# A change to a kernel

A Trainium2 kernel in Tile. Each change is traced through the code before it is run; then its result is given, and at the end why.

## The inputs

From the reference program:

~~~python
D_MODEL = 1024
BATCH = 1
SEQ = 1024
DEPTH = 2
GRID_W = 64
CTX_LEN = 256
HEAD_DIM = 64
BRANCH_W = D_MODEL // 2
MIX_W = 2 * BRANCH_W
NA_HEADS = BRANCH_W // HEAD_DIM
NA_WIN_ROWS = 8
NA_WIN_COLS = 16
GQA_HEADS = BRANCH_W // HEAD_DIM
GQA_KV_HEADS = 2
GQA_GROUP = GQA_HEADS // GQA_KV_HEADS
GQA_KV_W = GQA_KV_HEADS * HEAD_DIM
ROPE_THETA = 10000.0
ROPE_FREQS = HEAD_DIM // 4
Q_BLOCK = 128
RWKV_HEADS = BRANCH_W // HEAD_DIM
DECAY_LORA = 32
ICLR_LORA = 32
HY_WIDTH = BRANCH_W
HY_ORDER = 2
HY_POS_BANDS = 16
HY_POS_DIM = 1 + 2 * HY_POS_BANDS
HY_FILTER_HIDDEN = 64
HY_DECAY_TARGET = 1e-2
HY_FAST_DECAY_PCT = 0.3
HY_SLOW_DECAY_PCT = 1.5
NORM_EPS = 1e-6
RWKV_GN_EPS = 64e-5
N_ATTN_LAYERS = (DEPTH + 1) // 2
N_REC_LAYERS = DEPTH // 2
ATTN_SPLITS = (BRANCH_W, BRANCH_W, BRANCH_W, BRANCH_W, BRANCH_W, GQA_KV_W, GQA_KV_W, BRANCH_W)
ATTN_IN = 6 * BRANCH_W + 2 * GQA_KV_W
RWKV_SHIFT_W = 3 * BRANCH_W + 2 * DECAY_LORA + 2 * ICLR_LORA
~~~

The reference program's inputs, by name, type and shape:

~~~text
x: float32 [1, 1024, 1024]
c: float32 [1, 1024]
ctx: float32 [1, 256, 1024]
c_ctx: float32 [1024]
attn_norm: float32 [1, 1024]
attn_ada_w: float32 [1, 1024, 3072]
attn_ada_b: float32 [1, 3072]
attn_w_in: float32 [1, 1024, 3328]
na_rpb: float32 [1, 8, 15, 31]
gqa_q_gain: float32 [1, 64]
gqa_k_gain: float32 [1, 64]
attn_w_out: float32 [1, 1024, 1024]
rec_norm: float32 [1, 1024]
rec_ada_w: float32 [1, 1024, 3072]
rec_ada_b: float32 [1, 3072]
rec_w_in: float32 [1, 1024, 4224]
rwkv_mu: float32 [1, 1664]
rwkv_w0: float32 [1, 2, 512]
rwkv_w_up: float32 [1, 2, 32, 512]
rwkv_a0: float32 [1, 2, 512]
rwkv_a_up: float32 [1, 2, 32, 512]
rwkv_k_k: float32 [1, 512]
rwkv_k_a: float32 [1, 512]
rwkv_r_k: float32 [1, 8, 64]
rwkv_gn_w: float32 [1, 512]
rwkv_gn_b: float32 [1, 512]
hy_short: float32 [1, 3, 1536]
hy_w1: float32 [1, 33, 64]
hy_b1: float32 [1, 64]
hy_w2: float32 [1, 64, 64]
hy_b2: float32 [1, 64]
hy_w3: float32 [1, 64, 2048]
hy_b3: float32 [1, 2048]
hy_skip: float32 [1, 2, 512]
rec_w_out: float32 [1, 1024, 1024]
final_norm: float32 [1024]
~~~

## The kernel

This version passes the check below. Parts that the changes do not touch are left out, as marked.

~~~python
import math
from contextlib import ExitStack
from itertools import chain
import numpy as np
import concourse.bass as bass
import concourse.tile as tile
from concourse import mybir
F32 = mybir.dt.float32
F32R = mybir.dt.float32r
AF = mybir.ActivationFunctionType
ALU = mybir.AluOpType
AX = mybir.AxisListType
# ... lines 13 to 21 left out
def constants():
# ... lines 23 to 36 left out
    cs, sn = np.cos(ang.astype(np.float64)), np.sin(ang.astype(np.float64))
# ... lines 38 to 74 left out
    fw = np.zeros((128, 2, 4, 2, 2, 256), np.float32)
    iv = np.zeros((128, 2, 4, 2, 256), np.float32)
    for r in range(4):
        ph = np.mod(np.outer(4 * v + r, 2 * k + 1), 4096) * (math.pi / 2048)
        for i, m in enumerate((np.cos(ph), np.sin(ph))):
            hi = r12(m)
            lo = r12(m - hi.astype(np.float64))
# ... lines 82 to 98 left out
    return c
COL0 = (0, 8, 24, 32)
STG, STP = 5, 4
# ... lines 102 to 108 stand in the diff
PLAN = {b: [(b - 29, A4, False)] for b in range(29, 37)}
PLAN[35].append((0, B3, False))
PLAN[36].append((1, B3, False))
PLAN[37] = [(t, (0, 1, 2, 3), True) for t in (6, 7)]
PLAN[38] = [(t, (0, 1, 2, 3), True) for t in (4, 5)]
PLAN[39] = [(t, (0, 1, 2, 3), True) for t in (2, 3)]
PLAN[40] = [(t, (3,), True) for t in (0, 1)]
INVS = (0,2,5)
class Ordered:
    def __init__(self, nc, tc):
        self.pe, self.tc, self.on = nc.tensor, tc, False
    def keep(self, ins):
        if self.on:
            self.tc.keep_in_program_order(ins)
        return ins
    def matmul(self, *args, **kw):
# ... lines 125 to 133 stand in the diff
    def __init__(self, nc, tc, a, stop=None):
        self.nc, self.tc, self.a = Core(nc, tc), tc, a
        self.stop = stop
        self.wo = None
        self.rr = 0
# ... lines 139 to 144 left out
    def split(self, hi, lo, full, hi_eng="s", lo_eng="p"):
        nc = self.nc
        if hi_eng == "s":
            nc.scalar.copy(out=hi, in_=full)
        else:
            nc.vector.tensor_copy(out=hi, in_=full)
        e = nc.gpsimd if lo_eng == "p" else nc.vector
        e.tensor_tensor(out=lo, in0=full, in1=hi.bitcast(F32), op=ALU.subtract)
    def run(self):
        nc, tc, a = self.nc, self.tc, self.a
        with ExitStack() as st:
            self.dram = st.enter_context(tc.tile_pool(name="dram", bufs=1, space=DRAM))
            self.cp = st.enter_context(tc.tile_pool(name="const", bufs=1, reuse_waits="tile"))
            self.ident = self.cp.tile([128, 128], F32, name="ident")
# ... lines 159 to 171 left out
        raw = pool.tile([16, 128], F32, name="condraw", tag="sm", bufs=2)
# ... lines 173 to 176 left out
        ps = pp.tile([128, 512], F32, name="ps_cond", tag="t", bufs=3)
# ... lines 178 to 186 left out
        raw = wp.tile([24, 128], F32, name="ac_raw", tag="sm", bufs=2)
        nc.sync.dma_start(out=raw[0:16, :], in_=b_ap[0, 0:2048].rearrange("(f p) -> f p", p=128))
        nc.sync.dma_start(out=raw[16:24, :], in_=g_ap.rearrange("(f p) -> f p", p=128))
        pt = pp.tile([128, 512], F32, name="ps_ac", tag="t", bufs=3)
# ... lines 191 to 253 left out
        for k, ci, t0, n in cuts:
# ... lines 255 to 258 left out
        lo = xp.tile([128, 2, NT], F32R, name="xlo", tag=f"xl{f0}", bufs=1)
        for k, ci, t0, n in cuts:
# ... lines 261 to 265 left out
        ci = 1 if tt < 2 else 0
# ... lines 267 to 284 left out
    def wplan(self, w_ap, blocks, wp, cols=256):
# ... lines 286 to 292 left out
        w_ap, blocks, wp, raws, _ = self.wq
# ... lines 294 to 300 left out
        w_ap, _, wp, raws, ready = self.wq
# ... lines 302 to 314 left out
    def mm3(self, ps, ahi, alo, bhi, blo, nk=KT):
# ... lines 316 to 322 left out
        hi, lo = w
# ... lines 324 to 329 left out
        (hi, lo), (xhi, xlo) = w, x
        s = slice(tt * 128, (tt + 1) * 128)
        ps = pp.tile([128, 512], F32, name="g_ps", tag="g", bufs=3)
# ... lines 333 to 339 left out
        last = None
# ... lines 341 to 422 left out
            ones2 = gp.tile([128, 128], F32, name="ones2")
# ... lines 424 to 552 left out
    def load_k(self, pool, ks, bufs=4):
# ... lines 554 to 576 left out
        t, steps = (prev["t"], prev["steps"]) if prev else ([], 0)
# ... lines 578 to 584 left out
        for _ in range(steps - 1 if steps > 1 else steps):
# ... lines 586 to 591 left out
        nm = self.pool.tile([128, 1], F32, name="mn", tag="mn", bufs=8)
# ... lines 593 to 595 left out
        ps = self.ap.tile([128, 4, 128], F32, name="pt_ps", tag="t", bufs=2)
# ... lines 597 to 599 left out
    def unit(self, s, v, pt, rs, out, g, steps, after=None):
# ... lines 601 to 744 left out
        bias = []
# ... lines 746 to 751 left out
            b = pool.tile([128, 384], F32, name="bias", tag="bias", bufs=3)
# ... lines 753 to 821 left out
        self.split(mh, ml, m, lo_eng="v")
# ... lines 823 to 826 left out
        for ci, tiles in ((1, range(2)), (0, range(2, 10))):
# ... lines 828 to 891 left out
        raw = wp.tile([128, 128], F32, name="vecraw")
# ... lines 893 to 898 left out
        ps = pp.tile([128, 512], F32, name="ps_vec", tag="n", bufs=2)
        nc.tensor.transpose(ps[:, 0:128], raw, self.ident)
        nc.vector.tensor_copy(out=self.vec, in_=ps[:, 0:128])
    def col(self, n, i=0):
        o = self.vofs[n] + i
        return self.vec[:, o:o + 1]
# ... lines 905 to 1073 left out
    def rw_init(self):
        nc, tc, a = self.nc, self.tc, self.a
        self.fst = ExitStack()
        self.ep = self.fst.enter_context(tc.tile_pool(name="rwe", bufs=SETS[0], side="right", reuse_waits="tile"))
        self.fpst = ExitStack()
        fp = self.fp = self.fpst.enter_context(tc.tile_pool(name="rwf", bufs=2, side="right", reuse_waits="tile"))
        self.pst = ExitStack()
        self.banks = BANKS[0]
        self.rp = self.pst.enter_context(tc.tile_pool(name="rwpa", bufs=1, side="right", space=PSUM, reuse_waits="tile"))
        self.jobs = [(j, d) for j in range(4) for d in range(2)]
        self.seq = [[0, 1, 2, 3, 4], [0, 4, 3, 2, 1]]
        self.fr, self.nf, self.nl, self.inv = {}, 0, 0, []
        C = self.C = {}
# ... lines 1087 to 1090 left out
        C["gm"] = fp.tile([128, 2, 128], F32, name="gm", bufs=1)
        nc.sync.dma_start(out=C["gm"], in_=a["k_gmask"].rearrange("d p k -> p d k"))
        o = self.vofs["rwkv_k_a"]
        C["oka"] = fp.tile([128, 4], F32, name="oka", bufs=1)
        nc.vector.tensor_scalar(out=C["oka"], in0=self.vec[:, o:o + 4], scalar1=-1.0, scalar2=1.0, op0=ALU.mult, op1=ALU.add)
# ... lines 1096 to 1098 left out
    def rw_inv(self, n, first=False):
        while self.inv and n:
            n -= 1
            with self.tc.high_priority(1000) if first else ExitStack():
                if next(self.inv[0], 1):
                    self.inv.pop(0)
    def rw_unit(self, n):
        k, i = divmod(n, 5)
        return k, i, self.seq[self.jobs[k][1]][i]
    def rw_next_load(self):
        n, self.nl = self.nl, self.nl + 1
        k, i, q = self.rw_unit(n)
# ... lines 1111 to 1123 stand in the diff
        if i + 1 in cuts:
# ... lines 1125 to 1137 stand in the diff
        self.ones2 = sp.tile([128, 128], F32, name="ones2k")
        nc.sync.dma_start(out=self.ones2, in_=a["k_ones2"])
        self.e12 = sp.tile([128, 1], F32, name="e12")
# ... lines 1141 to 1178 left out
            x = sp.tile([96, NT], F32R, name="lx", tag="lx", bufs=2)
# ... lines 1180 to 1206 left out
    def rwkv(self):
        nc, tc, a = self.nc, self.tc, self.a
        self.pst.close()
        with ExitStack() as st:
            kp = st.enter_context(tc.tile_pool(name="rwk", bufs=1, reuse_waits="tile"))
            self.banks = BANKS[1]
            self.rp = st.enter_context(tc.tile_pool(name="rwp", bufs=1, space=PSUM, reuse_waits="tile"))
            wp = self.wp = st.enter_context(tc.tile_pool(name="rww", bufs=2, reuse_waits="tile"))
            C = self.C
            C["XT"] = [kp.tile([128, 4, 128], F32, name=f"XT{i}") for i in range(NX)]
            C["LO"] = [[kp.tile([128, 4, 128], F32, name=f"LO{d}{i}") for i in range(2)] for d in range(2)]
            for n, t in enumerate(C["XT"] + C["LO"][0] + C["LO"][1]):
                (nc.gpsimd if n % 2 else nc.vector).memset(t, 0.0)
            for n, sh in (("ident2", [128, 64]), ("ones2", [128, 128])):
                C[n] = kp.tile(sh, F32, name=n)
                nc.sync.dma_start(out=C[n], in_=a["k_" + n])
# ... lines 1223 to 1305 stand in the diff
        nc = self.nc
        Dt = self.ep.tile([128, 22], F32, name="Dt", bufs=4)
        if d == 0:
            nc.vector.memset(Dt[:, 21:22], 1.0)
        lanes = [self.dt([80, 32, 32], f"{x}{k}") for x in ("LD", "XD")]
        return {"j": j, "d": d, "Dt": Dt, "g": {}, "S": None, "lanes": lanes, "k": k}
    def rw_load(self, F, q):
        nc, fp = self.nc, self.fp
        j, d = F["j"], F["d"]
        rows, tok = slice(j * 128, j * 128 + 128), slice(q * 256, q * 256 + 256)
        sg = fp.tile([128, 2, 128], F32, name="sg", bufs=2)
        nc.sync.dma_start(out=sg, in_=self.SG[d][tok, rows].rearrange("(t p) f -> p t f", p=128))
        kkr = fp.tile([128, 3, 256], F32, name="kkr", bufs=2)
        nc.sync.dma_start(out=kkr[:, 1:3], in_=self.KK[rows, q])
        if q > 0:
# ... lines 1321 to 1335 stand in the diff
            for part in range(2):
                nc.tensor.matmul(ps[:, i, :], sgs[:, part, i, :], C["tri"][:, d, :], start=(part == 0), stop=(part == 1))
        E = fp.tile([128, 2, 128], F32, name="E", bufs=1)
        nc.scalar.activation(out=E, in_=ps[:, :, 0:128], func=AF.Exp, scale=-K0)
        AKR = G["AKR"] = wp.tile([128, 2, 2, 128], F32, name="AKR", bufs=bufs)
        if lat:
            nc.scalar.activation(out=AKR, in_=ps.rearrange("p i (a t) -> p i a t", a=2), func=AF.Exp, scale=K0)
        else:
            nc.scalar.activation(out=AKR[:, :, 1, :], in_=ps[:, :, 128:256], func=AF.Exp, scale=K0)
        off = 128 if d == 0 else 191
# ... lines 1346 to 1362 stand in the diff
        nc.vector.tensor_tensor(out=BK.rearrange("p q (a t) -> p q a t", t=64)[:, :, 0::3, :], in0=c2(v3(af)), in1=c2(E),
                                op=ALU.mult)
# ... lines 1365 to 1375 stand in the diff
        BK, AKR = G["BK"], G["AKR"]
        c0 = 0 if q > 0 else 64
        gp = [self.rps([128, 4, 128], "g_ps") for h in range(2)]
        for ci in range(4):
            i, c = divmod(ci, 2)
            zc = slice(64 * c, 64 * c + 64)
            for m in range(2):
                for h in range(2):
                    z, zo, f0 = slice(64 * h, 64 * h + 64), slice(64 * m, 64 * m + 64), 128 * c + 64 * m
# ... lines 1385 to 1391 stand in the diff
        for h in range(2):
            nc.vector.tensor_tensor(out=LG[:, h, :, c0:128], in0=gp[h][:, :, c0:128],
                                    in1=mask.unsqueeze(1).to_broadcast([128, 4, 128 - c0]), op=ALU.mult)
        ld = F["lanes"][0].rearrange("(q u b) s t -> q b s u t", q=5, b=4)[q]
# ... lines 1396 to 1400 left out
    def rw_vectors(self, n):
        k, i, q = self.rw_unit(n)
        F = self.fr[k]
        V = F["g"][q]["V"] = self.wp.tile([128, 2, 128], F32, name="V", bufs=2)
        rows = slice(F["j"] * 128, F["j"] * 128 + 128)
        vsrc = self.VT[q * 256:q * 256 + 256, rows].rearrange("(i c p) f -> c p i f", c=2, p=64)
        for c in range(2):
            self.nc.sync.dma_start(out=V[64 * c:64 * c + 64], in_=vsrc[1 - c])
    def rw_keys_turned(self, n):
        k, i, q = self.rw_unit(n)
        G = self.fr[k]["g"][q]
        ps = G["rh"] = self.rps([128, 4, 128], "rh_ps")
        for i in range(2):
            self.nc.tensor.transpose(ps[:, i::2, 0:64], G["AKR"][:, i, 1, :], self.ident)
    def rw_right(self, n):
        nc = self.nc
        k, i, q = self.rw_unit(n)
        G = self.fr[k]["g"][q]
        ps, V, LG = G.pop("rh"), G.pop("V"), G["LG"]
        for u in range(4):
            h, i = divmod(u, 2)
            for c in range(2):
                z, zo = slice(64 * (1 - c), 64 * (1 - c) + 64), slice(64 * c, 64 * c + 64)
                nc.tensor.matmul(ps[zo, u, 64:128], LG[z, h, 2 * i + c, 64:128], V[z, i, 64 * h:64 * h + 64], start=True,
                                 stop=True, tile_position=(64 * (1 - c), 64 * c))
        R = G["R"] = self.wp.tile([128, 4, 128], F32, name="R", bufs=3)
        nc.scalar.copy(out=R, in_=ps)
    def rw_invert(self, F, q0, q1):
        nc, C = self.nc, self.C
# ... lines 1430 to 1435 left out
        L, X = (t.rearrange("p (s t) -> p s t", t=32) for t in (L, X))
# ... lines 1437 to 1448 left out
    def rw_inverses(self, n):
        k, i, q = self.rw_unit(n)
        if i == 0:
            self.rw_inv(99)
        xd = self.fr[k]["lanes"][1].rearrange("(q u b) s t -> q b s u t", b=4, u=4)[q]
        for b in range(4):
            z = slice(32 * b, 32 * b + 32)
            self.nc.sync.dma_start(out=self.C["XT"][n % NX][z, :, z], in_=xd[b])
    def rw_prod(self, w, x, name):
        ps = self.rps([128, 4, 128], name)
        for u in range(4):
            self.nc.tensor.matmul(ps[:, u, :], w[:, u, :], x[:, u, :], start=True, stop=True)
        return ps
# ... lines 1462 to 1467 stand in the diff
        s0, t0 = (0, 32) if d == 0 else (32, 0)
        lf = G["LG"][:, :, :, 64:128].rearrange("p h (i c) t -> p c (h i) t", c=2)
# ... lines 1470 to 1478 stand in the diff
        ps = self.rw_prod(G.pop("LO"), G.pop("Z"), "z_ps")
        self.nc.vector.tensor_tensor(out=G["R"], in0=G["R"], in1=ps, op=ALU.subtract)
    def rw_solved(self, n):
        nc, wp = self.nc, self.wp
        k, i, q = self.rw_unit(n)
        F = self.fr[k]
        G = F["g"][q]
        UV = G["UV"] = wp.tile([128, 2, 2, 2, 64], F32, name="UV")
        rows = slice(F["j"] * 128, F["j"] * 128 + 128)
        vsrc = self.VT[q * 256:q * 256 + 256, rows].rearrange("(i c p) (h f) -> c p i h f", c=2, p=64, h=2)
        for c in range(2):
            nc.sync.dma_start(out=UV[64 * (1 - c):64 * (1 - c) + 64, :, c], in_=vsrc[c])
        ps = self.rw_prod(self.C["XT"][n % NX], G.pop("R"), "w_ps")
        At = G["At"] = wp.tile([128, 4, 64], F32, name="At", bufs=1)
        nc.scalar.copy(out=At, in_=ps[:, :, 0:64])
        pv = ps.rearrange("p (h i) k -> p i h k", h=2)
        for c in range(2):
            z = slice(64 * c, 64 * c + 64)
            nc.scalar.activation(out=UV[z, :, c], in_=pv[z, :, :, 64:128], func=AF.Copy, scale=-1.0)
    def rw_trans(self, n):
        nc, C, wp = self.nc, self.C, self.wp
        k, i, q = self.rw_unit(n)
        G = self.fr[k]["g"][q]
        AKR, LG, BT, At = G.pop("AKR"), G["LG"], G["BT"], G.pop("At")
        lat = q > 0
        PH = G["PH"] = wp.tile([128, 2, 2, 64], F32, name="PH")
        RT = G["RT"] = wp.tile([128, 2, 2, 64], F32, name="RT") if lat else None
        ps = self.rps([128, 2, 512], "ph_ps", "p")[:, :, 0:256].rearrange("p c (k i t) -> p c k i t", k=2, i=2)
        for i in range(2):
            for k in ((1, 0) if lat else (1,)):
                for h in range(2):
                    zo = slice(64 * h, 64 * h + 64)
                    for c in range(2):
                        z = slice(64 * c, 64 * c + 64)
                        rhs = BT[z, 2 * i + c, zo] if k else LG[z, h, 2 * i + c, 0:64]
                        nc.tensor.matmul(ps[zo, c, k, i, :], At[z, 2 * h + i, :], rhs, start=True, stop=True,
                                         tile_position=(64 * c, 64 * h))
# ... lines 1516 to 1519 left out
    def rw_own(self, n):
        nc = self.nc
        k, i, q = self.rw_unit(n)
        G = self.fr[k]["g"][q]
        LG, BT, UV = (G.pop(t) for t in ("LG", "BT", "UV"))
        sy = G["sy"] = self.rps([128, 2, 4, 64], "sy_ps", "y")
        for ci in range(4):
            i, c = divmod(ci, 2)
            for part in range(2 if q > 0 else 1):
                for h in range(2):
# ... lines 1530 to 1536 stand in the diff
        d, Dt, G = F["d"], F["Dt"], F["g"][q]
        n0 = 4 * q + (2 if d == 0 else 0)
        heads = [(h, slice(64 * h, 64 * h + 64)) for h in range(2)]
        def step(ci):
            i, c = divmod(ci, 2)
            sy, PH, RT, S = G["sy"], G["PH"], G["RT"], F["S"]
            if S is not None:
                for h, zo in heads:
# ... lines 1545 to 1560 stand in the diff
            if F["d"] == 0:
                self.nc.scalar.copy(out=yv, in_=G["sy"][:, 1])
            else:
                self.nc.vector.tensor_tensor(out=yv, in0=yv, in1=G["sy"][:, 1], op=ALU.add)
    def rw_bonus(self, j, q):
        nc, C, wp = self.nc, self.C, self.wp
        rows, tok = slice(j * 128, j * 128 + 128), slice(q * 256, q * 256 + 256)
        io = []
# ... lines 1569 to 1594 stand in the diff
        nc.vector.tensor_scalar(out=mu, in0=mu, scalar1=-1.0 / 64, scalar2=None, op0=ALU.mult)
        b16 = lambda t: t.unsqueeze(2).to_broadcast([128, 4, 64])
        nc.vector.tensor_tensor(out=y, in0=y, in1=b16(mu), op=ALU.add)
# ... lines 1598 to 1606 stand in the diff
        e.tensor_tensor(out=vr, in0=vr, in1=rs, op=ALU.mult)
# ... lines 1608 to 1628 stand in the diff
            return
        m = [wp.tile([128, 256], F32R, name="m1", tag="m1", bufs=2) for _ in range(2)]
        self.split(m[0], m[1], t)
        for p in range(2):
            nc.sync.dma_start(out=self.M1[p, j * 128:j * 128 + 128, q * 256 - 256:q * 256], in_=m[p].bitcast(F32))
    def reduced_sin(self, out, ps, bias, pool):
# ... lines 1635 to 1766 left out
    def hyena(self, wp, pp, z):
# ... lines 1768 to 1845 left out
        for c in range(2):
# ... lines 1847 to 1850 left out
            for o in range(2):
                Z = wp.tile([128, 2, 8, W], F32, name="zz", tag="zz", bufs=1)
                yield from forward(c, o, z, Z)
                z = [wp.tile([128, 8, W] if o == 0 else [128, 2, NL], F32R, name=f"z{p}", tag=f"z{p}", bufs=1) for p in range(2)]
                yield from inverse(c, o, Z, z)
# ... lines 1856 to 1858 left out
class Final:
    def __init__(self, k, st):
        self.k, self.nc, self.tc, self.a = k, k.nc, k.tc, k.a
        self.p = st.enter_context(self.tc.tile_pool(name="fw", bufs=1, side="right", reuse_waits="tile"))
        self.ssq = k.ep.tile([128, 8, 2], F32, name="fssq", bufs=1)
        self.w, self.x2, self.nm = {}, {}, 0
        k.m3 = {}
        self.cs = [slice(512 * h, 512 * h + 512) for h in range(2)]
    def take(self, pool, tag, dt=F32R, shape=(128, 512)):
        return pool.tile(list(shape), dt, name="f" + tag, tag=tag,
                         bufs=1 if tag in "LX" else SETS[0] if pool is self.k.ep else SETS[1])
    def pair(self, pool, dt=F32R):
        t = self.take(pool, "LG", dt, (128, 2, 512))
        return [t[:, i] for i in range(2)]
    def weights(self, k, tiles):
        self.w[k] = tiles
        for h in range(2):
            raw = self.raws[h]
            self.nc.sync.dma_start(out=raw, in_=self.a["rec_w_out"][128 * k:128 * k + 128, self.cs[h]])
            self.nc.gpsimd.tensor_tensor(out=raw, in0=raw, in1=self.gate1[h], op=ALU.mult)
            self.k.split(tiles[0][h], tiles[1][h], raw)
    def resid(self, t, tiles):
        self.x2[t] = tiles
        for h in range(2):
            self.nc.sync.dma_start(out=tiles[h], in_=self.k.X1[256 + t * 128:384 + t * 128, self.cs[h]])
    def project(self, t, ks, last):
        nc, k = self.nc, self.k
        m = {}
        for k0 in (4, 6, 0, 2):
            nk = 1 if k0 == 2 else 2
            if k0 in ks:
                self.nm += 1
                f = self.fm[self.nm % len(self.fm)].rearrange("p (i k t) -> p i k t", i=2, k=2)
                for i in range(2):
                    nc.sync.dma_start(out=f[:, i, 0:nk].bitcast(F32),
                                      in_=k.M1[i, 128 * k0:128 * (k0 + nk), 128 * t:128 * t + 128].rearrange("(k p) t -> p k t", p=128))
                for n in range(nk):
                    m[k0 + n] = f[:, :, n]
        if 3 in ks:
            q, z = t // 2 + 1, slice(128 * (t % 2), 128 * (t % 2) + 128)
            m[3] = k.m3[q][:, :, z]
        for h in range(2):
            ps = k.rps([128, 512], "fe_ps")
            k.mm3(ps, lambda n: m[ks[n]][:, 0], lambda n: m[ks[n]][:, 1], lambda n: self.w[ks[n]][0][h],
                  lambda n: self.w[ks[n]][1][h], nk=len(ks))
            x = self.x2[t][h]
            nc.vector.tensor_tensor(out=x, in0=x, in1=ps, op=ALU.add)
            if last:
# ... lines 1907 to 1911 left out
    def norm(self, t):
# ... lines 1913 to 1923 left out
        nc.scalar.activation(out=x[0], in_=x[0], func=AF.Copy, scale=rs)
        nc.vector.scalar_tensor_tensor(out=x[1], in0=x[1], scalar=rs, in1=self.fn[1], op0=ALU.mult, op1=ALU.mult)
        for h in range(2):
            nc.sync.dma_start(out=self.a["out"][t * 128:t * 128 + 128, self.cs[h]], in_=x[h])
    def after(self, b):
        nc, k, take = self.nc, self.k, self.take
        ep, wp = k.ep, k.wp
        four = lambda f: [[f(i, h) for h in range(2)] for i in range(2)]
        if b == 28:
            self.raws = self.pair(ep, F32)
            self.gate1 = [take(ep, t, F32) for t in ("AKR", "BT")]
            for h in range(2):
                nc.sync.dma_start(out=self.gate1[h], in_=k.AD[1][0, 2 * D + 512 * h:2 * D + 512 * h + 512].partition_broadcast(128))
            self.fm = self.pair(ep)
            for n in range(4, 8):
                self.weights(n, four(lambda i, h: self.p.tile([128, 512], F32R, name=f"fw{n}{i}{h}")))
        if 28 < b < 37:
            self.resid(b - 29, [take(ep if b < 32 else wp, t, F32) for t in ("AKR", "BT")])
        if b == 30:
            self.fm += self.pair(ep)
        if b == 33:
            lx = [take(ep, t, F32R, (128, D)) for t in "LX"]
            self.weights(0, [self.pair(ep), self.pair(wp)])
            self.weights(1, [[t[:, z] for z in self.cs] for t in lx])
        if b in (34, 35):
            self.weights(b - 32, [self.pair(wp) for _ in range(2)])
        if b in (36, 37):
            for q, t in zip((4, 3) if b == 36 else (2, 1), ("AKR", "BT")):
                k.m3[q] = take(wp, t, F32R, (128, 2, 256))
        if b == 37:
            self.fn = self.pair(wp, F32)
            for h in range(2):
                nc.sync.dma_start(out=self.fn[h], in_=self.a["final_norm"][self.cs[h]].partition_broadcast(128))
        for t, ks, last in PLAN.get(b, ()):
            self.project(t, ks, last)
def arrays_of(inputs):
    z = {}
    for n, v in inputs.items():
        v = np.asarray(v)
        if n in ("x", "ctx"):
# ... lines 1964 to 1985 left out
~~~

## The check

Each version is built for the chip and then run in the instruction-level simulator with its race detector on. The run must end, and the outputs must be finite and agree with the reference within bounds. A version can fail by a data race, a semaphore race, a deadlock, NaN or inf, wrong values, a read of memory that it has not written, or a refusal by the build. The simulator fills memory that was never written with NaN and refuses most reads of bytes that still belong to an earlier tile. Tile gives a tile its slot at its first write; tiles of one tag take their slots in the order in which the code first writes them, while other ready work may be reordered; a deadlock over slots is found when the kernel is built.

## Change 1, to the kernel above

~~~diff
--- before.py
+++ after.py
@@ -102,7 +102,7 @@
 BANKS = ({"f": 3}, {"f": 4, "p": 1, "y": 2})
 HPACE = [(2,1),(3,1),(4,0),(5,0),(8,1),(9,1),(6,2),(7,2),(10,1),(11,1),(12,1),(13,1),(14,0),(15,0)]
 FG = (2, 1, 1, 1)
-PACE = (5, 2, 2, 4)
+PACE = (5, 2, 1, 6)
 NX = 4
 SETS = (5, 8)
 A4, B3 = (4, 5, 6, 7), (0, 1, 2)
@@ -125,9 +125,25 @@
         return self.keep(self.pe.matmul(*args, **kw))
     def transpose(self, *args, **kw):
         return self.keep(self.pe.transpose(*args, **kw))
+class Queue:
+    def __init__(self, engine, tc):
+        self.engine, self.tc, self.on = engine, tc, False
+    def __getattr__(self, name):
+        f = getattr(self.engine, name)
+        if not self.on:
+            return f
+        def call(*args, **kw):
+            ins = f(*args, **kw)
+            self.tc.keep_in_program_order(ins)
+            return ins
+        return call
 class Core:
     def __init__(self, nc, tc):
         self.nc, self.tensor = nc, Ordered(nc, tc)
+        self.vector, self.scalar, self.gpsimd = (Queue(e, tc) for e in (nc.vector, nc.scalar, nc.gpsimd))
+    def ordered(self, on):
+        for e in (self.tensor, self.vector, self.scalar, self.gpsimd):
+            e.on = on
     def __getattr__(self, name):
         return getattr(self.nc, name)
 class K:
@@ -1111,13 +1127,12 @@
         if i == 0:
             self.fr[k] = self.rw_start(*self.jobs[k], k)
         self.rw_load(self.fr[k], q)
+        return self.fr[k], q
     def rw_next_front(self):
         n, self.nf = self.nf, self.nf + 1
         k, i, q = self.rw_unit(n)
         pool = (self.ep, SETS[0]) if n % sum(SETS) < SETS[0] else (self.wp, SETS[1])
-        with self.tc.issue_after(self.table.ins):
-            self.rw_front(self.fr[k], q, *pool)
-        return n, pool
+        return n, pool, self.rw_front(self.fr[k], q, *pool)
     def rw_ready(self, n):
         k, i, q = self.rw_unit(n)
         cuts = INVS if k == 0 else (0, 5)
@@ -1125,13 +1140,16 @@
             self.inv.append(self.rw_invert(self.fr[k], cuts[cuts.index(i + 1) - 1], i + 1))
             next(self.inv[0])
     def rw_whole(self):
-        self.rw_next_load()
-        n, pool = self.rw_next_front()
+        self.rw_cast(*self.rw_next_load())
+        n, pool, steps = self.rw_next_front()
         k, i, q = self.rw_unit(n)
         with self.tc.issue_after(self.table.ins):
+            for _ in steps:
+                pass
             for _ in self.rw_gram(self.fr[k], q, *pool):
                 pass
             self.rw_turned(self.fr[k], q, *pool)
+            self.rw_turned_out(self.fr[k], q, *pool)
         self.rw_ready(n)
     def rw_pre(self, sp):
         nc, a = self.nc, self.a
@@ -1223,83 +1241,107 @@
             while self.nf < 9:
                 self.rw_inv(PACE[0], True)
                 self.rw_whole()
-            self.rw_next_load()
-            at = lambda n: n if 0 <= n < 40 else None
-            st2 = ExitStack()
-            whole, late = None, None
+            self.rw_cast(*self.rw_next_load())
             self.rw_inverses(0)
             self.rw_vectors(0)
-            nc.tensor.on = True
-            for b in range(-4, 40):
-                step, vg = [None] * 4, None
-                if at(b) is not None:
-                    k, i, q = self.rw_unit(b)
-                    j, d = self.jobs[k]
-                    if i == 0 and d == 0:
-                        Y = wp.tile([128, 16, 64], F32, name="Y", bufs=2)
-                    if d == 1 and q > 0:
-                        vg = self.rw_bonus(j, q)
-                    step = list(self.rw_scan(b, Y))
-                if at(b + 5) is not None:
-                    self.rw_vectors(b + 5)
-                if at(b + 1) is not None:
-                    self.rw_solved(b + 1)
-                if at(b + 2) is not None:
-                    self.rw_second(b + 2)
-                if at(b + 3) is not None:
-                    self.rw_first(b + 3)
-                if late:
-                    self.rw_stats(*late)
-                self.rw_inv(PACE[1])
-                old, whole = whole, None
-                if self.nl < 40:
-                    self.rw_next_load()
-                if self.nf < 40:
-                    whole = self.rw_next_front()
-                fill = iter(())
-                if old:
-                    n, pool = old
-                    ko, io, qo = self.rw_unit(n)
-                    self.rw_turned(self.fr[ko], qo, *pool)
-                    fill = self.rw_gram(self.fr[ko], qo, *pool)
-                if at(b + 4) is not None:
-                    self.rw_keys_turned(b + 4)
-                self.rw_inv(PACE[2])
-                for s in range(4):
-                    if step[s]:
-                        step[s]()
-                    if s < 2:
-                        next(fill, None)
-                    if s == 2 and at(b + 4) is not None:
-                        self.rw_right(b + 4)
-                if old:
-                    self.rw_ready(old[0])
-                if late:
-                    self.rw_bonus_sum(late)
-                if at(b + 1) is not None:
-                    self.rw_trans(b + 1)
-                if late:
-                    self.rw_readout(*late)
-                late = (j, q, Y, vg) if vg else None
-                if b >= 0:
-                    self.rw_outputs(b, Y)
-                self.rw_inv(PACE[3])
-                if at(b + 1) is not None:
-                    self.rw_own(b + 1)
-                if at(b + 4) is not None and b > -4:
-                    self.rw_inverses(b + 4)
-                if b == 28:
-                    self.fpst.close()
-                    F = Final(self, st2)
-                if b >= 28:
-                    F.after(b)
-            self.rw_stats(*late)
-            self.rw_bonus_sum(late)
-            self.rw_readout(*late)
-            F.after(40)
-            nc.tensor.on = False
-            st2.close()
+            self.st2, self.late, self.last, self.whole, self.Y, self.F = ExitStack(), None, None, None, None, None
+            nc.ordered(True)
+            for b in range(-4, 41):
+                self.rw_round(b)
+            self.rw_split(self.last)
+            self.F.after(40)
+            nc.ordered(False)
+            self.st2.close()
         self.fst.close()
+    def rw_round(self, b):
+        nc, tc = self.nc, self.tc
+        at = lambda n: 0 <= n < 40
+        step, bonus = [None] * 4, None
+        late, last, old = self.late, self.last, self.whole
+        new = self.rw_next_load() if self.nl < 40 else None
+        if at(b):
+            k, i, q = self.rw_unit(b)
+            j, d = self.jobs[k]
+            if i == 0 and d == 0:
+                self.Y = self.wp.tile([128, 16, 64], F32, name="Y", bufs=2)
+            if d == 1 and q > 0:
+                bonus = self.rw_bonus(j, q)
+                next(bonus)
+            step = self.rw_scan(b)
+        if at(b + 5):
+            self.rw_vectors(b + 5)
+        if at(b + 1):
+            self.rw_solved(b + 1)
+        if last:
+            self.rw_split(last)
+        stats = self.rw_stats(late) if late else iter(())
+        next(stats, None)
+        if at(b + 2):
+            self.rw_second(b + 2)
+        next(stats, None)
+        front = iter(())
+        self.whole = None
+        if self.nf < 40:
+            self.whole = self.rw_next_front()
+            front = self.whole[2]
+        next(front, None)
+        next(stats, None)
+        self.rw_inv(PACE[1])
+        if at(b + 3):
+            self.rw_first(b + 3)
+        gram = iter(())
+        if old:
+            n, pool, _ = old
+            ko, _, qo = self.rw_unit(n)
+            old = (self.fr[ko], qo, *pool)
+            self.rw_turned(*old)
+            gram = self.rw_gram(*old)
+        if at(b + 4):
+            self.rw_keys_turned(b + 4)
+        next(front, None)
+        if step[0]:
+            step[0]()
+        next(gram, None)
+        if old:
+            self.rw_turned_out(*old)
+        next(front, None)
+        if step[1]:
+            step[1]()
+        next(gram, None)
+        self.rw_inv(PACE[2])
+        next(gram, None)
+        if new:
+            self.rw_cast(*new)
+        if step[2]:
+            step[2]()
+        if at(b + 4):
+            self.rw_right(b + 4)
+        next(stats, None)
+        if step[3]:
+            step[3]()
+        if at(b + 1):
+            self.rw_trans(b + 1)
+        if late:
+            self.rw_readout(late)
+        if at(b + 3):
+            self.rw_blocks(b + 3)
+        if at(b):
+            self.rw_outputs(b)
+        self.rw_inv(PACE[3])
+        if at(b + 1):
+            self.rw_own(b + 1)
+        if old:
+            self.rw_ready(n)
+        if at(b + 4) and b > -4:
+            self.rw_inverses(b + 4)
+        self.last, self.late = late, None
+        if bonus:
+            self.late = (j, q, self.Y, *next(bonus))
+        if b == 28:
+            self.fpst.close()
+            self.F = Final(self, self.st2)
+        if 28 <= b < 40:
+            self.F.after(b)
     def rps(self, shape, name, tag="f"):
         return self.rp.tile(shape, F32, name=name, tag=tag, bufs=self.banks[tag])
     def rw_start(self, j, d, k):
@@ -1321,15 +1363,21 @@
             nc.sync.dma_start(out=kkr[:, 0], in_=self.US[rows, tok])
         af = fp.tile([128, 256], F32, name="af", bufs=2)
         nc.sync.dma_start(out=af, in_=self.AS[d][rows, tok])
-        sgs = fp.tile([128, 2, 2, 128], F32R, name="sgs", bufs=2)
-        self.split(sgs[:, 0], sgs[:, 1], sg)
-        F["g"][q] = dict(kkr=kkr, af=af, sgs=sgs)
+        F["g"][q] = dict(kkr=kkr, af=af, sg=sg)
+    def rw_cast(self, F, q):
+        G = F["g"][q]
+        sgs = G["sgs"] = self.fp.tile([128, 2, 2, 128], F32R, name="sgs", bufs=2)
+        self.split(sgs[:, 0], sgs[:, 1], G.pop("sg"))
+        j = F["j"]
+        kd = G["kd"] = self.fp.tile([128, 256], F32, name="kd", bufs=2)
+        self.nc.scalar.activation(out=kd, in_=G["af"], func=AF.Identity, scale=self.col("rwkv_k_a", j), bias=self.C["oka"][:, j:j + 1])
+        self.nc.gpsimd.tensor_tensor(out=G["af"], in0=G["af"], in1=G["kkr"][:, 1], op=ALU.mult)
     def rw_front(self, F, q, wp, bufs):
         nc, C, fp = self.nc, self.C, self.fp
         j, d, Dt = F["j"], F["d"], F["Dt"]
         lat = q > 0
         G = F["g"][q]
-        kkr, af, sgs = (G.pop(n) for n in ("kkr", "af", "sgs"))
+        kkr, af, sgs, kd = (G.pop(n) for n in ("kkr", "af", "sgs", "kd"))
         K0 = math.exp(-0.5)
         ps = self.rps([128, 2, 256], "cs_ps")
         for i in range(2):
@@ -1346,17 +1394,17 @@
         nc.scalar.activation(out=Dt[:, 4 * q + 1:4 * q + 5].rearrange("p (i c) -> p i c", c=2),
                              in_=ps[:, :, off:off + 65:64], func=AF.Exp, scale=-K0)
         if d == 1 and q == 4:
-            nc.gpsimd.tensor_copy(out=Dt[:, 0:1], in_=Dt[:, 20:21])
+            nc.scalar.copy(out=Dt[:, 0:1], in_=Dt[:, 20:21])
+        yield
         v3 = lambda z: z.rearrange("p (q k) -> p q k", k=128)
         kv, kf = v3(kkr[:, 1]), v3(kkr[:, 2])
         if lat:
             nc.vector.tensor_tensor(out=AKR, in0=AKR, in1=kkr[:, 0:2].rearrange("p a (i t) -> p i a t", t=128), op=ALU.mult)
         else:
             nc.vector.tensor_tensor(out=AKR[:, :, 1, :], in0=AKR[:, :, 1, :], in1=kv, op=ALU.mult)
-        kd = fp.tile([128, 2, 128], F32, name="kd", bufs=1)
-        nc.scalar.activation(out=kd, in_=v3(af), func=AF.Identity, scale=self.col("rwkv_k_a", j), bias=C["oka"][:, j:j + 1])
+        kd = v3(kd)
         nc.vector.tensor_tensor(out=kd, in0=kd, in1=kf, op=ALU.mult)
-        nc.gpsimd.tensor_tensor(out=v3(af), in0=v3(af), in1=kv, op=ALU.mult)
+        yield
         BK = G["BK"] = fp.tile([128, 2, 256], F32, name="BK", bufs=2)
         c2 = lambda z: z.rearrange("p q (c t) -> p q c t", c=2)
         nc.vector.tensor_tensor(out=BK[:, :, 64:192], in0=kd, in1=E, op=ALU.mult)
@@ -1365,11 +1413,13 @@
     def rw_turned(self, F, q, wp, bufs):
         nc = self.nc
         G = F["g"][q]
-        ps = self.rps([128, 4, 128], "bk_ps")
+        ps = G["bk"] = self.rps([128, 4, 128], "bk_ps")
         for ci in range(4):
             nc.tensor.transpose(ps[:, ci, :], G["BK"][:, ci // 2, 128 * (ci % 2):128 * (ci % 2) + 128], self.ident)
+    def rw_turned_out(self, F, q, wp, bufs):
+        G = F["g"][q]
         BT = G["BT"] = wp.tile([128, 4, 128], F32, name="BT", bufs=bufs)
-        nc.scalar.copy(out=BT, in_=ps)
+        self.nc.scalar.copy(out=BT, in_=G.pop("bk"))
     def rw_gram(self, F, q, wp, bufs):
         nc, C = self.nc, self.C
         G = F["g"][q]
@@ -1385,7 +1435,7 @@
                     nc.tensor.matmul(gp[h][zo, ci, c0:128], BK[z, i, f0:f0 + 64],
                                      AKR[z, i, :, zc] if q > 0 else AKR[z, i, 1, zc], start=True, stop=True,
                                      tile_position=(64 * h, 64 * m))
-            if ci == 1:
+            if ci % 2:
                 yield
         LG = G["LG"] = wp.tile([128, 2, 4, 128], F32, name="LG", bufs=bufs)
         mask = C["gm"][:, F["d"], c0:128]
@@ -1462,6 +1512,13 @@
     def rw_first(self, n):
         nc = self.nc
         k, i, q = self.rw_unit(n)
+        G = self.fr[k]["g"][q]
+        ps = self.rw_prod(self.C["XT"][n % NX], G["R"], "y_ps")
+        Z = G["Z"] = self.wp.tile([128, 4, 128], F32, name="Z", bufs=1)
+        nc.scalar.copy(out=Z, in_=ps)
+    def rw_blocks(self, n):
+        nc = self.nc
+        k, i, q = self.rw_unit(n)
         F = self.fr[k]
         G, d = F["g"][q], F["d"]
         LO = G["LO"] = self.C["LO"][d][n % 2]
@@ -1470,9 +1527,6 @@
         for c in range(2):
             zs, t1 = slice(64 * c + s0, 64 * c + s0 + 32), 64 * c + t0
             nc.scalar.copy(out=LO[zs, :, t1:t1 + 32], in_=lf[zs, c, :, t0:t0 + 32])
-        ps = self.rw_prod(self.C["XT"][n % NX], G["R"], "y_ps")
-        Z = G["Z"] = self.wp.tile([128, 4, 128], F32, name="Z", bufs=1)
-        nc.scalar.copy(out=Z, in_=ps)
     def rw_second(self, n):
         k, i, q = self.rw_unit(n)
         G = self.fr[k]["g"][q]
@@ -1530,7 +1584,7 @@
                     zo = slice(64 * h, 64 * h + 64)
                     nc.tensor.matmul(sy[zo, part, ci, :], LG[:, h, ci, 0:64] if part else BT[:, ci, zo], UV[:, i, c, h, :],
                                      start=(ci == 0 and part == 0), stop=False, skip_group_check=True, tile_position=(0, 64 * h))
-    def rw_scan(self, n, Y):
+    def rw_scan(self, n):
         nc, wp = self.nc, self.wp
         k, _, q = self.rw_unit(n)
         F = self.fr[k]
@@ -1545,16 +1599,15 @@
                     nc.tensor.matmul(sy[zo, 0, ci, :], PH[zo, i, c, :], S[zo], start=False, stop=True, skip_group_check=True,
                                      tile_position=(64 * h, 64 * h))
             t = F["S"] = wp.tile([128, 64], F32, name="S", bufs=4)
-            with self.tc.high_priority(60):
-                nc.scalar.activation(out=t, in_=sy[:, 0, ci, :], func=AF.Copy, scale=Dt[:, n0 + ci:n0 + ci + 1])
+            nc.scalar.activation(out=t, in_=sy[:, 0, ci, :], func=AF.Copy, scale=Dt[:, n0 + ci:n0 + ci + 1])
             if q > 0:
                 for h, zo in heads:
                     nc.tensor.matmul(sy[zo, 1, ci, :], RT[zo, i, c, :], S[zo], start=False, stop=True, skip_group_check=True,
                                      tile_position=(64 * h, 64 * h))
         return [lambda ci=ci: step(ci) for ci in (range(4) if d == 0 else range(3, -1, -1))]
-    def rw_outputs(self, n, Y):
+    def rw_outputs(self, n):
         k, _, q = self.rw_unit(n)
-        F = self.fr[k]
+        F, Y = self.fr[k], self.Y
         G = F["g"].pop(q)
         if q > 0:
             yv = Y[:, 4 * q - 4:4 * q, :]
@@ -1569,26 +1622,20 @@
         for n, src in (("k", self.KK[rows, q, 1, :]), ("a", self.AS[0][rows, tok]), ("b", self.AS[1][rows, tok]),
                        ("r", self.US[rows, tok]), ("v", self.US[1024 + j * 128:1152 + j * 128, tok]),
                        ("g", self.G1[rows, q * 256 - 256:q * 256])):
-            t = wp.tile([128, 256], F32, name=f"io{n}", tag="iovg" if n in "vg" else "io", bufs=4)
+            t = wp.tile([128, 256], F32, name=f"io{n}", tag="iovg" if n in "vg" else "ioa" if n == "a" else "io", bufs=3 if n in "kbra" else 4)
             nc.sync.dma_start(out=t, in_=src)
             io.append(t)
+        yield
         k, a0, a1, r, v, g = io
         nc.gpsimd.tensor_tensor(out=a0, in0=a0, in1=a1, op=ALU.add)
         nc.gpsimd.tensor_scalar(out=a0, in0=a0, scalar1=0.5, scalar2=-1.0, op0=ALU.mult, op1=ALU.add)
         nc.gpsimd.tensor_scalar(out=a0, in0=a0, scalar1=self.col("rwkv_k_a", j), scalar2=1.0, op0=ALU.mult, op1=ALU.add)
         nc.gpsimd.tensor_tensor(out=a0, in0=a0, in1=k, op=ALU.mult)
         nc.vector.scalar_tensor_tensor(out=a0, in0=a0, scalar=self.col("rwkv_r_k", j), in1=r, op0=ALU.mult, op1=ALU.mult)
-        return v, g, a0
-    def rw_bonus_sum(self, late):
-        nc = self.nc
-        v, g, a0 = late[3]
-        ps = self.rps([128, 256], "bo_ps")
-        for h in range(2):
-            zo = slice(64 * h, 64 * h + 64)
-            nc.tensor.matmul(ps[zo], self.C["ones2"][zo, zo], a0[zo], start=True, stop=True, tile_position=(64 * h, 64 * h))
-        nc.vector.tensor_tensor(out=v, in0=v, in1=ps, op=ALU.mult)
-    def rw_stats(self, j, q, Y, vg):
+        yield v, g, a0
+    def rw_stats(self, late):
         nc, wp = self.nc, self.wp
+        j, q, Y, _, _, a0 = late
         y = Y[:, 4 * q - 4:4 * q, :]
         mu = wp.tile([128, 4], F32, name="gmu")
         nc.vector.tensor_reduce(out=mu, in_=y, axis=AX.X, op=ALU.add)
@@ -1598,9 +1645,11 @@
         vr = wp.tile([128, 4], F32, name="gvr")
         sq = wp.tile([128, 4, 64], F32, name="gsq", tag="ro", bufs=2)
         nc.scalar.activation(out=sq, in_=y, func=AF.Square)
+        yield
         nc.vector.tensor_reduce(out=vr, in_=sq, axis=AX.X, op=ALU.add)
         e = nc.gpsimd
         e.tensor_scalar(out=vr, in0=vr, scalar1=1.0 / 64, scalar2=64e-5, op0=ALU.mult, op1=ALU.add)
+        yield
         rs = wp.tile([128, 4], F32, name="grs")
         nc.scalar.activation(out=rs, in_=vr, func=AF.Ln)
         nc.scalar.activation(out=rs, in_=rs, func=AF.Exp, scale=-0.5)
@@ -1608,21 +1657,31 @@
         e.tensor_tensor(out=vr, in0=vr, in1=rs, op=ALU.mult)
         e.tensor_scalar(out=vr, in0=vr, scalar1=-0.5, scalar2=1.5, op0=ALU.mult, op1=ALU.add)
         e.tensor_tensor(out=vr, in0=vr, in1=rs, op=ALU.mult)
+        yield
         nc.vector.tensor_tensor(out=y, in0=y, in1=b16(vr), op=ALU.mult)
-    def rw_readout(self, j, q, Y, vg):
+        yield
+    def rw_readout(self, late):
         nc, wp = self.nc, self.wp
-        v, g, _ = vg
-        ps = self.rps([128, 4, 64], "yt_ps")
+        j, q, Y, v, g, a0 = late
+        ps = self.rps([128, 256], "bo_ps")
+        pt = self.rps([128, 4, 64], "yt_ps")
+        for h in range(2):
+            zo = slice(64 * h, 64 * h + 64)
+            nc.tensor.matmul(ps[zo], self.C["ones2"][zo, zo], a0[zo], start=True, stop=True, tile_position=(64 * h, 64 * h))
         for ci in range(4):
             for h in range(2):
                 zo = slice(64 * h, 64 * h + 64)
-                nc.tensor.matmul(ps[zo, ci, :], Y[zo, 4 * q - 4 + ci, :], self.ident[zo, zo], start=True, stop=True,
+                nc.tensor.matmul(pt[zo, ci, :], Y[zo, 4 * q - 4 + ci, :], self.ident[zo, zo], start=True, stop=True,
                                  tile_position=(64 * h, 64 * h))
-        t = wp.tile([128, 256], F32, name="yo", tag="ro", bufs=2)
-        nc.scalar.activation(out=t, in_=ps.rearrange("p i t -> p (i t)"), func=AF.Identity,
+        nc.vector.tensor_tensor(out=v, in0=v, in1=ps, op=ALU.mult)
+        t = a0
+        nc.scalar.activation(out=t, in_=pt.rearrange("p i t -> p (i t)"), func=AF.Identity,
                              scale=self.col("rwkv_gn_w", j), bias=self.col("rwkv_gn_b", j))
         nc.vector.tensor_tensor(out=t, in0=t, in1=v, op=ALU.add)
         nc.gpsimd.tensor_tensor(out=t, in0=t, in1=g, op=ALU.mult)
+    def rw_split(self, late):
+        nc, wp = self.nc, self.wp
+        j, q, _, _, _, t = late
         if j == 3:
             m = self.m3[q]
             self.split(m[:, 0], m[:, 1], t)
~~~

### Trace

1. Diff, hunk by hunk.
   - `PACE` goes from (5, 2, 2, 4) to (5, 2, 1, 6). `PLAN`, below it, is unchanged.
   - `Queue` and `Core.ordered` keep program order on Vector, Scalar and GpSimd too.
   - `rw_next_load` returns (F, q); `rw_next_front` returns a generator; `rw_whole` drains it.
   - The main loop becomes `rw_round(b)` for b in -4..40; `rw_split(self.last)` and `F.after(40)` follow.
   - `rw_cast` takes over the sgs split, kd (bufs 2) and af*kk. The Dt copy moves from GpSimd to Scalar.
   - `rw_turned_out` takes the BT copy; `rw_gram` yields after ci 1 and ci 3.
   - `rw_blocks` takes the LO copies out of `rw_first`.
   - `rw_bonus` and `rw_stats` become generators. Tags are io (3), ioa (3) and iovg (4).
   - `rw_readout` takes `bo_ps` and `yt_ps` and writes into a0. `rw_split` gets the tail that writes `m3[q]` or M1.

2. PSUM slots, tag "f", 4 banks. Can an in-order PE need a fifth bank whose release comes later? In a middle round the order is w_ps (solved), z_ps (second), cs_ps (front), y_ps (first), each with its readers directly behind it in code. Then come bk_ps, rh_ps and two g_ps, which makes 4 live. `rw_turned_out` releases bk, the third `next(gram)` releases both g, and `rw_right` releases rh. Only afterwards does `rw_readout` take bo and yt. "p" is two banks and "y" is two, 4+2+2 = 8. The peak is exactly 4 and no first write waits on a reader placed behind it, so this closes.

3. Front tiles. Before the loop, unit 9 is loaded and cast (nl = 10, nf = 9). Round -4 loads unit 10 into the slots of unit 8, whose front is finished. Front 9 has two yields, so the three `next(front)` calls run it to the end, BK included. `rw_cast(10)` then takes sgs and kd from unit 8's slots. Round b loads unit b+14, fronts b+13 and grams b+12. The last load is at b=25, the last front at b=26, and the last gram, which reads `C["gm"]`, at b=27; `fpst.close()` is at b=28. The moved names sg, sgs and kd are all set before `G.pop`. Closed.

4. Unit sets. AKR of n is written in round n-13 and popped by `rw_trans` in round n-1; unit n+13 writes that slot in round n. LG and BT of n are written in round n-12, popped in n-1, and their slots are reused in n+1. R (bufs 3): `rw_right(b+4)` comes when b+2 and b+3 are still live, which makes three. Closed.

5. LO and Z. Could `rw_second` miss LO now that `rw_blocks` writes it late? `rw_blocks(n)` is in round n-3 and `rw_second(n)` in round n-2, so it is set. `C["LO"][d][n % 2]` is rewritten by n+2 in round n-1, after that read. Z has one slot: `rw_second(b+2)` reads it before `rw_first(b+3)` writes it. XT[n % 4] is read last by `rw_solved(n)` in round n-1 and rewritten in round n. Closed.

6. Inversions. Job k's generator is appended in round 5k-8. The previous one is drained by the `rw_inv` calls made up to round 5k-9, so `next(self.inv[0])` meets a fresh generator. The new PACE only moves steps. Closed.

7. Bonus tiles. a0 of round b lives until `rw_split` in round b+2, which comes after that round's `rw_bonus`: three live a0 tiles against ioa bufs 3. v and g go in `rw_readout` one round later: four against bufs 4. k, a1 and r are done within the round, and a1 shares tag io with bufs 3. `rw_stats` has five yields; four calls reach the y scaling before `rw_readout`. Closed.

8. Operand legality. The Dt copy on Scalar is SBUF to SBUF. New GpSimd work reads only SBUF (af, kkr). The split's GpSimd subtract reads sg and sgs in SBUF. bo_ps is read by Vector and yt_ps by Scalar. The Trainium skill says GpSimd cannot access PSUM; nothing here asks it to.

9. The delayed split. The old loop ran `self.rw_readout(*late)` with the `m3` write inside it, one round after the bonus. Now a round does `if last: self.rw_split(last)` and ends with `self.last, self.late = late, None`, so the write comes two rounds after. Does every reader still come later? The readers are in `Final.project`: `if 3 in ks:`, `q, z = t // 2 + 1, ...`, `m[3] = k.m3[q][:, :, z]`.

10. By hand at the end. Unit 36 is divmod(36, 5) = (7, 1); job 7 is (3, 1), and seq[1][1] gives q = 4.
    - Round 36: the bonus runs, `self.late` = (3, 4, ...). `F.after(36)` takes `m3[4]` and `m3[3]` as fresh tiles from wp; `take` writes nothing.
    - Round 37: last is None, since unit 35 has q = 0 and so no bonus. `rw_readout(late)` leaves its result in a0 and does not write `m3`. Then `self.last` = late for q=4. `F.after(37)` runs `PLAN[37]`: t = 6 and 7, ks (0, 1, 2, 3), so q = 6//2+1 = 4 and `m3[4]` goes into `k.mm3` as operand.
    - Round 38: `rw_split(last)` writes `m3[4]` for the first time.

    So the read in round 37 precedes every write of that tile. In the old loop, `rw_readout` in round 37 wrote it just before `F.after(37)`.

11. Does another line write `m3[4]` earlier? `m3` is set empty in `Final.__init__`, filled by `take` in `after`, and written only by the split in `rw_split`. The tags AKR and BT in wp are shared with other tiles, so the bytes would be an older tile's. The same happens for q=3 (read in round 38, split in 39) and q=2 (read in 39, split in 40). Only q=1 is in time: `rw_split(self.last)` precedes `F.after(40)`.

12. M1, the DRAM twin. `PLAN[35]` and `PLAN[36]` read rows of j 0..2 only; the last of those is unit 29, split in round 31. In time.

13. Ranking. Steps 2 to 8 close. Steps 10 and 11 are certain on every schedule: since trace order defines the dependencies, Tile orders the late split after the matmul that reads the tile. Expected is a refusal for reading a tile that nothing has written; a complaint at build time over a tile without a slot is the lesser possibility.

Verdict before the run: it reads memory that it has not written, or goes out of bounds (chance of passing: 3 in 100).

### Result

The version read memory that it had not written, or went out of bounds.

~~~text
RuntimeError: Attempt to read data for sbuf tensor fAKR_25314 (id: 3348) accessed memory that's potentially conflicting with
  - AKR_22905 (line 1388, 
~~~

## Trying a fix

Steps 10 and 11 found it: the refused `fAKR_25314` (id 3348) is likely `m3[4]`, and `AKR_22905` from line 1388, in `rw_front`, is the older tile under tag AKR. The message is cut there. `PLAN` must follow the delayed split; moving its entries keeps that delay.

~~~diff
--- before.py
+++ after.py
@@ -110,8 +110,7 @@
 PLAN[35].append((0, B3, False))
 PLAN[36].append((1, B3, False))
-PLAN[37] = [(t, (0, 1, 2, 3), True) for t in (6, 7)]
-PLAN[38] = [(t, (0, 1, 2, 3), True) for t in (4, 5)]
-PLAN[39] = [(t, (0, 1, 2, 3), True) for t in (2, 3)]
-PLAN[40] = [(t, (3,), True) for t in (0, 1)]
+PLAN[38] = [(t, (0, 1, 2, 3), True) for t in (6, 7)]
+PLAN[39] = [(t, (0, 1, 2, 3), True) for t in (4, 5)]
+PLAN[40] = [(t, (0, 1, 2, 3), True) for t in (2, 3)] + [(t, (3,), True) for t in (0, 1)]
 INVS = (0,2,5)
 class Ordered:
~~~

The splits of `m3[4]`, `m3[3]`, `m3[2]` in rounds 38, 39, 40 now precede their projections, and `m3[1]` stays in time before `F.after(40)`. In wp, five residuals and two `m3` tiles under each of AKR and BT make seven against `SETS[1]` = 8, so the longer-lived residuals block nothing; `fe_ps` still has its reader behind it. What remains is the left-out body of `norm` and a fault elsewhere in the ordered queues that the early stop hid. Chance of passing: 85 in 100.

The patched version passed the check.

The pass confirms that moving the `PLAN` entries suffices; the version was not run on a chip. It does not show which tile `fAKR_25314` was. The patch cures the fault: each product that reads `m3` now follows its split. It gives up the projections in round 37, and those of t = 2, 3 now come after the last round. Splitting `m3` before `F.after` in the readout round is another place to mend.

## Why change 1 failed

The rule, that a read needs an earlier write of that tile, is stated with the check. Taking a tile from a pool writes nothing, so in a reused slot a read placed before the first write meets an older tile's bytes. The old plan was safe because `rw_readout` itself wrote `m3` in round 37, before `F.after(37)`. By the code a chip would multiply those stale bytes, so it is harmed too; not run.

The trace in hindsight. The trace's forecast was right, for the true cause: steps 10 and 11 hold, and the patched version passed once the plan followed the split.

Step 7 is false in "`rw_stats` has five yields": the diff shows four, and the four `next(stats, None)` calls still run the scaling of y.

Step 12 is false in "`PLAN[35]` and `PLAN[36]` read rows of j 0..2 only": both also hold an `A4` item, blocks 4 to 7. Its dates for the j 0..2 rows hold: unit 29, split in round 31.

Step 13's doubt is settled: the message is an error at a read of an SBUF tensor, not a build refusal over a slot.

To carry over. When a pipelined loop moves a write of a tile to a later round, list each reader's round, here from the schedule table `PLAN`, and check that every read that needs the write still follows it.
